# A change to a kernel

A Trainium2 kernel in raw Bass. Each change is traced through the code before it is run; then its result is given, and at the end why.

## The inputs

From the reference program:

~~~python
D_MODEL = 1024
BATCH = 1
SEQ = 512
DEPTH = 2
DEC_BATCH = 8
DEC_SEQ = 1
PAST_LEN = 2048
PAGE_SIZE = 128
N_META = 16
N_HEADS = 8
HEAD_DIM = 64
N_KV_HEADS = 4
GROUP = N_HEADS // N_KV_HEADS
ROT_DIM = HEAD_DIM // 4
ROPE_THETA = 500000.0
ATT_W = N_HEADS * HEAD_DIM
KV_W = N_KV_HEADS * HEAD_DIM
N_IDX_HEADS = 8
IDX_DIM = 64
IDX_ROT_DIM = IDX_DIM // 4
IDX_W_SCALE = (N_IDX_HEADS * IDX_DIM) ** -0.5
TOPK_MAX = 256
QBLOCK = 128
N_REC_HEADS = 4
REC_KEY_DIM = 128
REC_VAL_DIM = 128
REC_W = N_REC_HEADS * REC_KEY_DIM
REC_V = N_REC_HEADS * REC_VAL_DIM
REC_CHUNK = 64
D_FF = -(-8 * D_MODEL // (3 * 256)) * 256
EPS = 1e-6
SPLIT_SIZES = (ATT_W, KV_W, KV_W, N_IDX_HEADS * IDX_DIM, IDX_DIM, N_IDX_HEADS,
               REC_W, REC_W, REC_V, REC_V, D_MODEL, D_MODEL)
D_IN = sum(SPLIT_SIZES)
kernel_name = "meta_dsa_hgrn2_gated_hybrid_step"
_drawn_inputs = setup_inputs
def setup_inputs(seed: int = 0) -> dict:
    key = jax.random.key(seed)
    ks = jax.random.split(key, 24)
    f32 = jnp.float32
    n_pages = PAST_LEN // PAGE_SIZE
    n_pool = (DEC_BATCH * n_pages * 5) // 4
    def nrm(k, shape, scale):
        return jax.random.normal(k, shape, f32) * scale
    def gain(k, shape):
        return 1.0 + 0.01 * jax.random.normal(k, shape, f32)
    page_table = jax.random.permutation(ks[7], n_pool)[:DEC_BATCH * n_pages].reshape(DEC_BATCH, n_pages).astype(jnp.int32)
    return {
        "x_prompt": nrm(ks[0], (BATCH, SEQ, D_MODEL), 1.0),
        "x_sample": nrm(ks[1], (DEC_BATCH, DEC_SEQ, D_MODEL), 1.0),
        "cache_k": nrm(ks[2], (DEPTH, n_pool, PAGE_SIZE, N_KV_HEADS, HEAD_DIM), 1.0),
        "cache_v": nrm(ks[3], (DEPTH, n_pool, PAGE_SIZE, N_KV_HEADS, HEAD_DIM), 1.0),
        "cache_idx_k": nrm(ks[4], (DEPTH, n_pool, PAGE_SIZE, IDX_DIM), 1.0),
        "state_rec": nrm(ks[5], (DEPTH, DEC_BATCH, N_REC_HEADS, REC_KEY_DIM, REC_VAL_DIM), 0.5),
        "page_table": page_table,
        "meta_tokens": nrm(ks[6], (N_META, D_MODEL), 1.0),
        "w_in": nrm(ks[8], (DEPTH, D_MODEL, D_IN), D_MODEL ** -0.5),
        "norm_mix": gain(ks[9], (DEPTH, D_MODEL)),
        "q_norm": gain(ks[10], (DEPTH, HEAD_DIM)),
        "k_norm": gain(ks[11], (DEPTH, HEAD_DIM)),
        "lb_raw": nrm(ks[12], (DEPTH, REC_W), 0.1),
        "rec_norm": gain(ks[13], (DEPTH, REC_VAL_DIM)),
        "w_pa": nrm(ks[14], (DEPTH, ATT_W, D_MODEL), ATT_W ** -0.5),
        "w_pb": nrm(ks[15], (DEPTH, REC_V, D_MODEL), REC_V ** -0.5),
        "w_o": nrm(ks[16], (DEPTH, D_MODEL, D_MODEL), D_MODEL ** -0.5),
        "norm_ffn": gain(ks[17], (DEPTH, D_MODEL)),
        "w_gu": nrm(ks[18], (DEPTH, D_MODEL, 2 * D_FF), D_MODEL ** -0.5),
        "w_down": nrm(ks[19], (DEPTH, D_FF, D_MODEL), D_FF ** -0.5),
    }
def setup_inputs(seed=0):
    import zlib
    import numpy as np
    out = dict(_drawn_inputs(seed))
    spreads = {}
    factors = {'norm_mix': 4.014, 'q_norm': 8.0, 'k_norm': 5.218, 'rec_norm': 8.0, 'norm_ffn': 4.936}
    for name, (base, spread) in spreads.items():
        noise = np.random.default_rng([zlib.crc32(name.encode()), seed]).standard_normal(out[name].shape)
        drawn = base * np.exp(spread * noise) if base else spread * noise
        out[name] = __import__('jax').numpy.asarray(drawn.astype(out[name].dtype))
    for name, factor in factors.items():
        out[name] = (out[name] * factor).astype(out[name].dtype)
    return out
~~~

## The kernel

This version passes the check below. Parts that the changes do not touch are left out, as marked.

~~~python
def constants():
    import numpy as np
    P, T, TP = 128, 536, 528
    parts, where, at = [], {}, 0
    def add(name, a):
        nonlocal at
        full = np.zeros((P, a.shape[1]), np.float32)
        full[: a.shape[0]] = a
        where[name] = (at, a.shape[0], a.shape[1])
        parts.append(full)
        at += a.shape[1]
    i = np.arange(P)
# ... lines 13 to 16 left out
    for base in (0, 64):
# ... lines 18 to 48 left out
    for lev in range(7):
# ... lines 50 to 54 left out
def build(nc, t, out):
# ... lines 56 to 61 left out
    P = 128
    DEPTH, DM, DFF = 2, 1024, 2816
    NP, NB = 512, 8
    META = 16
    TP = NP + META
    T = TP + NB
    HT = T // 2
    KT = DM // P
# ... lines 70 to 74 left out
    TILES = [(128 * j, min(128, TP - 128 * j)) for j in range(5)]
# ... lines 76 to 79 left out
    HALVES = [64, 32, 16, 8, 4, 2, 1]
# ... lines 81 to 93 left out
    items = ["norm1"] + [("rope", n) for n in (12, 8, 9, 10, 11)]
    items += ["sample_w", "swapped_i", ("sumsq", 4), "index_weights", ("sumsq", 5), ("rope", 4), "new_key_dots",
              ("key_turn", 0)]
    for r in range(8):
        if r < 7:
            items.append(("key_turn", r + 1))
        items += [("key_dots", r)] + IN_ROUND.get(r, [])
    items += ["sample_v"] + [("tokens", j) for j in range(5)]
    items += ["new_score"]
    items += [("dots", j, h) for j in range(1, 5) for h in range(8)]
    items += ["ties", "starts"]
    BEHIND = {7: ["new_flag", ("slots", 0), ("slots", 1)], 8: [("slots", 2), ("slots", 3)], 13: [("sel_turn", 0)],
              14: [("sel_dots", 0), ("sel_turn", 1)], 15: [("sel_dots", 1), ("sel_turn", 2)],
              16: [("sel_dots", 2), ("sel_turn", 3)], 17: [("sel_dots", 3)], 18: ["sel_rows"], 20: ["sel_probs"],
              21: ["sel_pv"], 22: ["sel_swap"]}
    for n in sorted(BEHIND):
        items += BEHIND[n]
    for n in range(4):
# ... lines 112 to 120 stand in the diff
    items += ["rec_sums"] + [("rec_spread", h) for h in range(4)]
    items += ["norm2"]
    if len(items) % 2:
        items.append("none")
    ITEM = {name: n for n, name in enumerate(items)}
    ITEMS = len(items)
    csts, where = t["constants"], t["where"]
    ctx = ExitStack()
    with ctx:
        def sb(name, shape, dt=f32):
            return ctx.enter_context(nc.sbuf_tensor(name, shape, dt))
# ... lines 132 to 138 stand in the diff
        cst = sb("cst", [P, t["resident"]])
        level_mask = sb("level_mask", [P, 8, P], u8)
        params = sb("params", [P, DEPTH + 1, 27])
        par = sb("par", [P, 27])
        mix_gain = sb("mix_gain", [P, KT])
# ... lines 144 to 159 left out
        new_score = sb("new_score", [NB, 1])
# ... lines 161 to 164 left out
        flag = sb("flag", [NB, 1])
        row_base = sb("row_base", [P, 1])
        s_tok = sb("s_tok", [NB, 328])
        w_tok = sb("w_tok", [P, 5, 8])
        w_page = sb("w_page", [P, 8, 8])
        w_new = sb("w_new", [NB, 8, 8])
        swapped = sb("swapped", [P, 8, NB])
        q_idx = sb("q_idx", [P, P])
        q_sel = sb("q_sel", [P, 2, NB, 8])
        sc_page = sb("sc_page", [P, P + 1])
        new_tmp = sb("new_tmp", [NB, 64])
        sel_s = sb("sel_s", [P, 2, 64])
        sel_p = sb("sel_p", [64, 260])
        sel_c = sb("sel_c", [64, 4])
        sel_new = sb("sel_new", [64, 8])
        sel_pT = sb("sel_pT", [P, 192])
# ... lines 181 to 187 stand in the diff
                n *= d
            n *= 1 if dt == u8 else 4
            assert offset + n <= size, (name, offset + n, size)
            return nc.alloc_sbuf_tensor_at(name, shape, dt, offset=base + offset)
        TB = T * 4
        A = place("proj_att", [P, 13, T], 0)
        PB0 = 29248
        B = place("proj_rec", [P, 16, T], PB0)
# ... lines 196 to 198 left out
        o = PB0 + 16 * TB
        tok = place("tok", [P, 5, 584], o); o_tok = o; o += 5 * 584 * 4
        k_dup = place("k_dup", [P, 2, T], o); o += 2 * TB
        sc = place("sc", [P, 1680], o); o_sc = o; o += 1680 * 4
        ki_dup = place("ki_dup", [P, T], o); o_ss = o; o += TB
# ... lines 204 to 206 left out
        rnorm = place("rnorm", [P, T], o_ss + TB)
        k_sel = place("k_sel", [P, 16, 256], 6 * TB)
        v_sel = place("v_sel", [P, 16, 256], o_v)
        o_p = 6 * TB
# ... lines 211 to 217 left out
        slot_b = place("slot_b", [P, NB, 2, P], o_p + 6 * 544 + 2048)
        slot_x = place("slot_x", [P, 2, 2, 136], o_v)
        E = place("E", [P, 2, TP], o_ss)
        pT = place("pT", [P, 2, 5, P], o_ss + 2 * TP * 4)
        sel_turned = [place("sel_turned", [P, 512], o_ss)[:, :], state[:, :, :].rearrange("p a b -> p (a b)")]
        sq = place("sq", [P, 2, T], o_v)
        std = place("std", [P, T], o_v + 2 * TB)
        tmp = place("tmp", [P, 2, T], o_v + 3 * TB)
        rope = place("rope", [P, 2, T], o_v + 5 * TB)
        relu = place("relu", [P, 2, TP], o_v + 5 * TB)
# ... lines 228 to 234 stand in the diff
        rec_hl = place("rec_hl", [P, 2, 4, T], o_tok + 8 * TB, f32r)
        v_tok = place("v_tok", [P, 5, 512], o_tok + 8 * TB)
        decayed = place("decayed", [P, 2, 512], o_tok + 8 * TB + 10240)
        v_s = place("v_s", [NB, 512], o_tok + 8 * TB + 14336)
        k_s = place("k_s", [NB, 512], 8 * TB + 4 * TP * 4)
        o_A = o_tok + 16 * TB
        Asc = place("Asc", [P, 4, 512], o_A)
        Atail = place("Atail", [16, 4, 16], o_A + 8192)
        v_blk = place("v_blk", [NB, NB, P], o_A + 8448)
        merged = place("merged", [P, 2, KT, T], 0, f32r)
        att_f = place("att_f", [P, KT, T], KT * TB)
        gate_dram = nc.dram_tensor("gate_scratch", [KT, P, 2, T], f32)
        mix = place("mix", [P, 2, T], 18 * TB)
        hidden = place("hidden", [P, 2, 12, T], 0, f32r)
        silu = place("silu", [P, T], 24 * TB)
        act_f = place("act_f", [P, T], 25 * TB)
        x_rows = place("x_rows", [P, 5, DM], 0)
        y_rows = place("y_rows", [P, 2, DM], 12 * TB)
        level_f = place("level_f", [P, 8, P], 12 * TB)
        acc = [ctx.enter_context(nc.psum_tensor(f"acc{i}", [P, 2, 512], f32)) for i in range(2)]
        work = [ctx.enter_context(nc.psum_tensor(f"work{i}", [P, 1024], f32)) for i in range(2)]
        def gate_in(which, k):
            return normed[:, which, k, :].bitcast(f32)
# ... lines 258 to 274 left out
        S = {n: sem(n) for n in (
            "vector_order scalar_order gpsimd_order loads_ready x_landed x_ready par_ready squares squares_used "
            "normed_hi normed_lo square_sum rec_acted gate_acted silu_done up_scaled qk_squares qk_normed roped dup_landed ki_dup_landed rope_landed "
            "page_rows_ready pages_gathered0 pages_gathered1 index_done dots_done topk bounds_exp x_turned "
            "weights_ready count_ready count_done list_part mask_counts slots_ready flag_ready "
            "masks_ready setup rows_ready k_gathered0 k_gathered1 k_gathered2 k_gathered3 v_gathered row_mask exps probs att_hi att_lo q_sel_ready "
# ... lines 281 to 286 left out
        def wait(eng, name, L, per, n):
            eng.wait_ge(S[name], L * per + n)
        def hold(eng):
            eng.sem_inc(S["held"], 1)
        def slot_of(item):
            return ITEM[item] % 2
        def wait_filled(eng, L, item):
            eng.wait_ge(filled[ITEM[item] % 2], L * (ITEMS // 2) + ITEM[item] // 2 + 1)
            return work[ITEM[item] % 2][:, :]
# ... lines 296 to 320 left out
        def _(sync):
# ... lines 322 to 343 left out
            for l in range(DEPTH):
# ... lines 345 to 348 left out
                for at, src in ((16, t["q_norm"][l]), (17, t["k_norm"][l])):
                    for half in range(2):
                        sync.dma_start(params[64 * half:64 * half + 64, l, at:at + 1],
                                       src.rearrange("(p o) -> p o", o=1)).then_inc(S["loads_ready"], 16)
            with sync.Fori(0, DEPTH) as L:
                def load(u, q, slot, src, kt):
# ... lines 355 to 358 left out
                    sync.dma_start(raw[slot][:, 0:kt, :], src).then_inc(raw_ready[slot], 16)
# ... lines 360 to 364 left out
                for n, tile in enumerate(A_TILES):
# ... lines 366 to 373 left out
                    for i in range(4):
                        load(UC + g * 4 + i, UC // 4 + g, i,
                             cols(t["w_in"], g * 256 + 3656 + (i % 2) * 1024 + (i // 2) * P), KT)
                def load_merge(n):
# ... lines 378 to 389 stand in the diff
                hold(sync)
                kp, vp, kip, ksm, vsm, kism = out[2], out[3], out[4], out[6], out[7], out[8]
                for dst, lo, n in ((kp, 0, 256), (vp, 256, 256), (kip, 512, 64)):
                    d = dst[ds(L, 1), 0, :, :].rearrange("l t c -> (l t) c")
# ... lines 394 to 399 left out
                for h in range(4):
                    if h < 2:
                        wait(sync, "k_decayed", L, 1, 1)
                        hold(sync)
                        wait_filled(sync, L, "k_sample")
                        hold(sync)
                    else:
                        sync.wait_ge(S["s0_stored"], L * 64 + 16 * (h - 1))
                        hold(sync)
                        wait_filled(sync, L, ("rec_sample", h - 2))
                        hold(sync)
# ... lines 411 to 416 stand in the diff
                wait(sync, "state_ready", L, 20, 20)
                sync.dma_start(out[5][ds(L, 1), 0, :, :, :].rearrange("l h k v -> k (l h) v"), state[:, :, :])\
                    .then_inc(S["state_stored"], 16)
                hold(sync)
# ... lines 421 to 438 left out
            for j, (r0, n) in enumerate(TILES_ALL):
# ... lines 440 to 453 left out
        def _(pool):
            pool.wait_ge(S["par_ready"], 1)
            with pool.Fori(0, DEPTH) as L:
                def rest(u, slot, kt):
                    s = slot % 2
                    pool.wait_ge(hi_done, L * UNITS + u + 5)
                    pool.tensor_tensor(w_lo[s][:, 0:kt, :], raw[slot][:, 0:kt, :], w_hi[s][:, 0:kt, :].bitcast(f32),
                                       ALU.subtract).then_inc(lo_done, 1)
# ... lines 462 to 511 left out
                def gather(part):
                    src, dst, done = ((t["cache_k"], k_sel, f"k_gathered{part % 4}"),
# ... lines 514 to 528 left out
                pool.memset(Asc[:, :, :], 0.0).then_inc(S["scores_cleared"], 1)
                pool.memset(Atail[:, :, :], 0.0).then_inc(S["scores_cleared"], 1)
# ... lines 531 to 544 left out
        def _(pe):
            ident = C("ident")
            def transpose(dst, src):
                k = src.shape[0]
                return pe.transpose(dst, src, ident[0:k, 0:k])
# ... lines 550 to 558 left out
            with pe.Fori(0, DEPTH) as L:
                def begin(item):
                    pe.wait_ge(drained[slot_of(item)], L * (ITEMS // 2) + ITEM[item] // 2 + 1)
                    return work[slot_of(item)][:, :]
                def finish(mm, item):
                    mm.then_inc(filled[slot_of(item)], 1)
# ... lines 565 to 693 left out
                for j in range(1, 5):
                    r0, n = TILES[j]
# ... lines 696 to 799 left out
                def qk(h, j):
                    r0, n = TILES[j]
# ... lines 802 to 805 left out
                    kv, p0 = h // 2, 64 * (h % 2)
# ... lines 807 to 812 left out
                def turn(h, j):
                    r0, n = TILES[j]
# ... lines 815 to 822 left out
                def pv(n2, j):
                    r0, n = TILES[j]
                    ps = begin(("pv", n2, j))
# ... lines 826 to 832 left out
                    finish(mm, ("pv", n2, j))
# ... lines 834 to 843 left out
                            qk(2 * nn + 1, nj)
                        turn(2 * n2, j)
                        turn(2 * n2 + 1, j)
                        pv(n2, j)
# ... lines 848 to 881 stand in the diff
                    if h == 0:
                        wait_drained(pe, L, "k_sample")
                    wait(pe, "v_blk_ready", L, 4, h + 1)
                    for half in range(2):
                        mm = pe.matmul(ps[:, half * 512:(half + 1) * 512], k_s[:, h * P:(h + 1) * P],
                                       v_blk[:, half * 4:half * 4 + 4, :], start=True, stop=True)
                    finish(mm, ("rank1", h))
                def rec_sample(h):
                    ps = begin(("rec_sample", h))
                    wait(pe, "s0_ready", L, 32, 8 * h + 8)
                    for b in range(NB):
                        mm = pe.matmul(ps[:, b:b + 1], s0[:, h % 2, b, :], B[:, h, TP + b:TP + b + 1], start=True, stop=True)
                    finish(mm, ("rec_sample", h))
                for c in range(5):
                    r0, n = TILES[c]
                    ps = begin(("decayed", c))
                    wait(pe, "k_decayed", L, 1, 1)
                    for h in range(4):
                        mm = transpose(ps[0:n, h * P:(h + 1) * P], X1[:, h, r0:r0 + n])
                    finish(mm, ("decayed", c))
                    ps = begin(("rec_out", c))
                    wait(pe, "q_decayed", L, 1, 1)
                    wait(pe, "state_ready", L, 20, 4 * c) if c else wait(pe, "forget", L, 9, 9)
                    for h in range(4):
                        a = Asc[:, h, c * P:(c + 1) * P] if c < 4 else Atail[:, h, :]
# ... lines 907 to 919 left out
                wait(pe, "att_hi", L, 4, 4)
                wait(pe, "att_lo", L, 4, 4)
# ... lines 922 to 982 left out
        def _(act):
# ... lines 984 to 987 left out
            def gain_hi(k, gain):
                act.activation(normed[:, 0, k, :], x[:, k, :], ACT.Copy, scale=gain).then_inc(S["normed_hi"], 1)
# ... lines 990 to 997 left out
            act.activation(lb_tmp[:, 2:4, :], lb_tmp[:, 0:2, :], ACT.Exp).then_inc(S["bounds_exp"], 1)
# ... lines 999 to 1003 left out
            with act.Fori(0, DEPTH) as L:
                so = Order(act, S["scalar_order"], L, SCA)
                def drain_to(dst, item, func=ACT.Copy, src=None, **kw):
                    ps = wait_filled(act, L, item)
                    act.activation(dst, ps if src is None else src, func, **kw).then_inc(drained[slot_of(item)], 1)
                def root(item):
                    drain_to(halves(rnorm[:, :]), item, ACT.Sqrt, pair(work[slot_of(item)]), scale=1.0 / DM, bias=eps[:, 0:1])
# ... lines 1011 to 1024 left out
                def qk_square(m):
# ... lines 1026 to 1029 left out
                    act.activation(sq[:, m % 2, :], A[:, order[m], :], ACT.Square).then_inc(S["qk_squares"], 1)
                def head_root(m):
# ... lines 1032 to 1034 left out
                    drain_to(halves(std[:, :]), ("sumsq", n), ACT.Sqrt, pair(work[slot_of(("sumsq", n))]),
                             scale=1.0 / 64, bias=eps[:, 0:1])
                def key_turn(r):
                    if r >= 2:
                        wait_filled(act, L, ("key_dots", r - 2))
                    drain_to(idx_turned[:, r % 2, :], ("key_turn", r))
                def key_dots(r):
                    if r >= 2:
                        wait(act, "index_done", L, 9, r)
                    drain_to(idx_relu[:, r % 2, :], ("key_dots", r), ACT.Relu)
# ... lines 1045 to 1049 left out
                drain_to(s_tok[:, 256:328], "sample_w", src=work[slot_of("sample_w")][0:NB, 0:72])
                wait(act, "roped", L, 11, 1)
                act.dma_start(ki_dup[64:128, :], A[0:64, 12, :]).then_inc(S["ki_dup_landed"], 16)
                split_front(9)
                drain_to(swapped[:, 4:8, :].rearrange("p a b -> p (a b)"), "swapped_i",
                         src=work[slot_of("swapped_i")][:, 0:32])
# ... lines 1056 to 1059 left out
                drain_to(new_tmp[:, :], "new_key_dots", ACT.Relu, work[slot_of("new_key_dots")][0:NB, 0:64])
                key_turn(0)
                for r in range(8):
# ... lines 1063 to 1071 left out
                    for step in IN_ROUND.get(r, ()):
                        if step == "swapped_q":
                            drain_to(swapped[:, 0:4, :].rearrange("p a b -> p (a b)"), "swapped_q",
                                     src=work[slot_of("swapped_q")][:, 0:32])
# ... lines 1076 to 1081 left out
                    if r == 5:
                        wait(act, "roped", L, 11, 7)
                        for m in range(2):
                            act.dma_start(k_dup[0:64, m, :], A[64:128, 4 + m, :]).then_inc(S["dup_landed"], 16)
                            act.dma_start(k_dup[64:128, m, :], A[0:64, 4 + m, :]).then_inc(S["dup_landed"], 16)
                act.drain().then_inc(hi_done, 3)
                drain_to(s_tok[:, 0:256], "sample_v", src=work[slot_of("sample_v")][0:NB, 0:256])
                for j, (r0, n) in enumerate(TILES_ALL):
                    drain_to(tok[0:n, j, :], ("tokens", j), src=work[slot_of(("tokens", j))][0:n, 0:584])
# ... lines 1091 to 1099 left out
                for j in range(1, 5):
                    n = TILES[j][1]
                    for h in range(8):
# ... lines 1103 to 1106 left out
                        drain_to(relu_buf(m, n, w), ("dots", j, h), ACT.Relu, work[slot_of(("dots", j, h))][0:n, 0:w])
                        if m >= 4 and m % 4 == 0:
                            rec_unit(m // 4 - 1)
                def sel_turn(r):
# ... lines 1111 to 1116 left out
                    act.activation(sel_turned[1], ps[:, 512:1024], ACT.Copy).then_inc(drained[slot_of(("sel_turn", r))], 1)
# ... lines 1118 to 1146 left out
                for n2 in range(4):
                    for j in range(5):
                        n, w = TILES[j][1], WIDTH[j]
                        for s in range(2):
                            e = n2 * 10 + j * 2 + s
                            wait(act, "row_mask", L, 40, e + 1)
                            act.activation(E[0:n, s, 0:w], E[0:n, s, 0:w], ACT.Exp, bias=row_st[0:n, s, 1:2],
                                           accum_out=row_st[0:n, s, 2:3]).then_inc(S["exps"], 1)
                        for s in range(2):
                            h = 2 * n2 + s
                            ps = wait_filled(act, L, ("turn", h, j))
                            if j < 4:
                                act.activation(pT[:, s, 0:j + 1, 0:n], ps[:, 0:(j + 1) * P].rearrange("p (c t) -> p c t", t=P),
                                               ACT.Copy).then_inc(drained[slot_of(("turn", h, j))], 1)
                            else:
                                so(act.activation(pT[:, s, 0:4, 0:n], ps[:, 0:512].rearrange("p (c t) -> p c t", t=P)[:, :, 0:n],
                                                  ACT.Copy))
                                act.activation(pT[0:16, s, 4, 0:n], ps[0:16, 512:512 + n], ACT.Copy)\
                                    .then_inc(drained[slot_of(("turn", h, j))], 1)
                        r0 = TILES[j][0]
                        drain_to(A[:, n2, r0:r0 + n], ("pv", n2, j), src=work[slot_of(("pv", n2, j))][:, 0:n])
                for h in range(4):
                    wait(act, "forget", L, 9, 2 * h + 2)
                    act.activation(B[:, 4 + h, 0:TP], B[:, 4 + h, 0:TP], ACT.Ln).then_inc(S["log_forget"], 1)
                for n in range(4):
                    if n == 0:
                        wait_drained(act, L, ("pv", 3, 3))
                        hold(act)
                        wait_drained(act, L, ("pv", 3, 4))
                        hold(act)
# ... lines 1177 to 1204 stand in the diff
                    drain_to(decayed[0:n, c % 2, :], ("decayed", c), src=work[slot_of(("decayed", c))][0:n, 0:512])
                    ps = work[slot_of(("rec_out", c))][:, 0:512].rearrange("p (h t) -> p h t", t=P)[:, :, 0:n]
                    drain_to(B[:, 8:12, r0:r0 + n], ("rec_out", c), src=ps)
                    if c:
                        drain_to(B[:, 7 + c, TP:T], ("rec_sample", c - 1), src=work[slot_of(("rec_sample", c - 1))][:, 0:NB])
                wait_drained(act, L, ("rec_sample", 3))
                wait_drained(act, L, ("rec_sample", 2))
                def rec_square(h):
                    if h >= 2:
                        wait(act, "rec_squares_used", L, 2, h - 1)
                    act.activation(sq[:, h % 2, :], B[:, 8 + h, :], ACT.Square).then_inc(S["rec_squares"], 1)
# ... lines 1216 to 1220 left out
                drain_to(halves(std[:, :]), "rec_sums", ACT.Sqrt, pair(work[slot_of("rec_sums")]), scale=1.0 / P,
# ... lines 1222 to 1224 left out
                for h in range(4):
                    wait(act, "rec_f", L, 4, h + 1)
                    act.activation(rec_hl[:, 0, h, :], B[:, 8 + h, :], ACT.Copy).then_inc(S["rec_hi"], 1)
# ... lines 1228 to 1271 left out
            for j, (r0, n) in enumerate(TILES_ALL):
# ... lines 1273 to 1277 left out
                act.activation(y_rows[0:n, j % 2, :], work[j % 2][0:n, :], ACT.Copy).then_inc(S["y_ready"], 1)
# ... lines 1279 to 1281 left out
        def _(vec):
# ... lines 1283 to 1296 left out
            for l in range(2):
                TT(lb_tmp[:, l, :], raws[:, l, :], lb_tmp[:, 4, :], ALU.subtract).then_inc(S["setup"], 1)
# ... lines 1299 to 1308 left out
            TT(params[:, 0, 19:23], lb_tmp[:, 0, :], lb_tmp[:, 0, :], ALU.subtract).then_inc(S["setup"], 1)
            TT(lb_tmp[:, 4, :], lb_tmp[:, 0, :], lb_tmp[:, 1, :], ALU.add).then_inc(S["setup"], 1)
            vec.wait_ge(S["setup"], 12)
            TT(params[:, 1, 19:23], lb_tmp[:, 4, :], lb_tmp[:, 0, :], ALU.subtract).then_inc(S["setup"], 1)
# ... lines 1313 to 1336 left out
            with vec.Fori(0, DEPTH) as L:
                vo = Order(vec, S["vector_order"], L, VEC)
                def drain_ins(ins, item):
                    ins.then_inc(drained[slot_of(item)], 1)
# ... lines 1341 to 1365 left out
                def rope_tile(n):
# ... lines 1367 to 1371 left out
                    drain_ins(TT(halves(tmp[0:rows, m % 2, :]), pair(ps)[0:rows], halves(rope[0:rows, 1, :]), ALU.mult),
                              ("rope", n))
                def qk_norm(n):
# ... lines 1375 to 1378 left out
                    STT(A[:, n, :], A[:, n, :], gain, std[:, :], ALU.mult, ALU.mult).then_inc(S["qk_normed"], 1)
                def key_score(r):
# ... lines 1381 to 1385 left out
                    vec.tensor_reduce(sc_page[:, r * 16:r * 16 + 16], buf, AX.X, ALU.add).then_inc(S["index_done"], 1)
# ... lines 1387 to 1405 left out
                drain_ins(STT(w_page[:, :, :], ps[:, 0:8].unsqueeze(1).broadcast_to((P, 8, 8)), IDX_SCALE,
# ... lines 1407 to 1419 left out
                vec.tensor_reduce(new_score[:, :], new_tmp[:, :], AX.X, ALU.add).then_inc(S["index_done"], 1)
# ... lines 1421 to 1439 left out
                for p0 in (0, 64):
                    s = p0 // 64
                    for side in range(2):
                        src = (A if side == s else swapped)[p0:p0 + 64]
                        src = src[:, s:4:2, TP:T] if side == s else src[:, s:4:2, :]
# ... lines 1445 to 1458 left out
                drain_ins(TT(sc_page[:, P:P + 1], ps[:, 0:1], C("not_last"), ALU.add), "new_score")
# ... lines 1460 to 1489 left out
                for j in range(1, 5):
# ... lines 1491 to 1508 left out
                    r0 = TILES[j][0]
# ... lines 1510 to 1516 left out
                vec.tensor_reduce(counts[:, 0:1], above[:, :], AX.X, ALU.add).then_inc(S["mask_counts"], 1)
                vec.tensor_reduce(counts[:, 1:2], equal[:, :], AX.X, ALU.add).then_inc(S["mask_counts"], 1)
# ... lines 1519 to 1526 left out
                drain_ins(TT(ties_left[:, :], ties_left[:, :], ps[:, 3:4], ALU.subtract), "ties")
# ... lines 1528 to 1532 left out
                vec.tensor_reduce(counts[:, 0:1], above[:, :], AX.X, ALU.add).then_inc(S["mask_counts"], 1)
# ... lines 1534 to 1551 left out
                drain_ins(vec.tensor_copy(lists[:, 136:137], ps[:, 0:1]), "starts")
# ... lines 1553 to 1562 left out
                for half in range(2):
                    TT(slot_b[:, :, half, :], slot_o[:, half:half + 1, :].broadcast_to((P, NB, P)),
                       C("page_row").unsqueeze(2).broadcast_to((P, NB, P)), ALU.mult).then_inc(S["slots_ready"], 1)
                hold(vec)
                next_part()
                def new_flag():
                    ps = wait_filled(vec, L, "new_flag")
                    drain_ins(vec.tensor_copy(flag[:, :], ps[0:NB, 0:1]), "new_flag")
                def pick(r):
# ... lines 1572 to 1579 left out
                    drain_ins(TT(slot_x[:, :, :, :], slot_x[:, :, :, :], got[:, :, :, 0:136], ALU.mult), ("slots", r))
# ... lines 1581 to 1593 left out
                def sel_dots(r):
                    ps = wait_filled(vec, L, ("sel_dots", r))
                    dst = sel_s[:, :, :].rearrange("p a (b c) -> p (a b) c", c=8)[:, 4 * r:4 * r + 4, :]
                    drain_ins(TT(dst, ps[:, 0:32].rearrange("p (a c) -> p a c", c=8),
# ... lines 1598 to 1604 left out
                def sel_rows():
# ... lines 1606 to 1608 left out
                    drain_ins(vec.tensor_copy(sel_p[:, 0:256], ps[0:64, 0:256]), "sel_rows")
# ... lines 1610 to 1626 left out
                def sel_probs():
                    ps = wait_filled(vec, L, "sel_probs")
                    vo(vec.tensor_copy(sel_pT[:, 0:128], ps[:, 0:128]))
                    drain_ins(vec.tensor_copy(sel_pT[0:NB, 128:192], ps[0:NB, 128:192]), "sel_probs")
                def sel_pv():
                    ps = wait_filled(vec, L, "sel_pv")
                    drain_ins(vec.tensor_copy(sel_o[:, :, :, :].rearrange("p a b c -> p (a b c)"), ps[:, 0:64]), "sel_pv")
                    wait_drained(vec, L, "sel_pv")
                def sel_swap():
                    ps = wait_filled(vec, L, "sel_swap")
                    pso = ps[:, 0:64].rearrange("p (a b c) -> p a b c", a=2, b=NB)
                    for s in range(2):
                        for side in range(2):
                            src = (sel_o[:, :, :, :] if side == s else pso)[64 * side:64 * side + 64, :, :, 2 * s + side]
                            vec.tensor_copy(A[64 * side:64 * side + 64, s:4:2, TP:T], src).then_inc(S["att_ready"], 1)
                    vec.drain().then_inc(drained[slot_of("sel_swap")], 1)
# ... lines 1643 to 1713 left out
                for h in range(4):
                    TS(B[:, 4 + h, :], B[:, 4 + h, :], par[:, 23 + h:24 + h], par[:, 19 + h:20 + h], ALU.mult, ALU.add)\
                        .then_inc(S["forget"], 1)
                    wait(vec, "forget", L, 9, 2 * h + 1)
                    TS(K[:, h, :], B[:, 4 + h, :], -1.0, 1.0, ALU.mult, ALU.add).then_inc(S["forget"], 1)
                vec.wait_ge(S["state_stored"], L * 16 + 16)
                vec.memset(state[:, :, :], 0.0).then_inc(S["forget"], 1)
                for h in range(4):
                    wait(vec, "log_forget", L, 4, h + 1)
                    for r0, n in TILES:
                        lf = B[:, 4 + h, r0:r0 + n]
                        vec.tensor_tensor_scan(lf, C("ones")[:, 0:n], lf, 0.0, ALU.mult, ALU.add)\
# ... lines 1726 to 1776 stand in the diff
                        .then_inc(S["v_blk_ready"], 1)
                wait_drained(vec, L, "v_sample")
                make_v_blk(0)
                for c in range(5):
# ... lines 1781 to 1786 left out
                    vec.drain().then_inc(drained[slot_of(("state", c))], 1)
                    if c < 4:
                        ps = wait_filled(vec, L, ("rank1", c))
                        vec.wait_ge(S[f"s0_landed{c % 2}"], L * 32 + 16 * (c // 2) + 16)
                        for b in range(NB):
                            STT(s0[:, c % 2, b, :], s0[:, c % 2, b, :], B[:, 4 + c, TP + b:TP + b + 1],
                                ps[:, b * P:(b + 1) * P], ALU.mult, ALU.add).then_inc(S["s0_ready"], 1)
                        vec.drain().then_inc(drained[slot_of(("rank1", c))], 1)
# ... lines 1795 to 1812 left out
                for h in range(4):
# ... lines 1814 to 1816 left out
                    vec.drain().then_inc(drained[slot_of(("rec_spread", h))], 1)
# ... lines 1818 to 1917 left out
~~~

## The check

Each version is built for the chip and then run in the instruction-level simulator with its race detector on. The run must end, and the outputs must be finite and agree with the reference within bounds. A version can fail by a data race, a semaphore race, a deadlock, NaN or inf, wrong values, a read of memory that it has not written, or a refusal by the build. The simulator fills memory that was never written with NaN and refuses most reads of bytes that still belong to an earlier tile. The race detector takes semaphore waits and drains, with what follows from them, as order. Queue order serves between TensorE's matmuls and transposes, except in the row-tile case below; on another engine it does not order a compute instruction's write after an earlier compute instruction's read, whatever the distance. It also counts as data races, when nothing orders them, two engines on one PSUM bank and 32-partition quadrant, reads included; two matmuls from different row tiles of one tiling mode into one bank and quadrant; and two Pool instructions in which different Q7 cores both read or both write the same 16 partitions, the cores being counted from each operand's start partition. A wait on an engine's compute instruction covers its earlier compute instructions. Most reads of SBUF or PSUM bytes last written under another tensor's name are refused, padding included.

## Change 1, to the kernel above

~~~diff
--- before.py
+++ after.py
@@ -112,9 +112,11 @@
         for j in range(5):
             items += [("turn", 2 * n, j), ("turn", 2 * n + 1, j), ("pv", n, j)]
     LEVELS = [7, 0, 1, 2, 3, 4, 5, 6]
-    turns = [("v_turn", c) for c in range(5)] + ["v_sample", "k_sample"]
+    TURNS = {0: [("v_turn", 0), ("v_turn", 1), ("v_turn", 2)], 1: [("v_turn", 3)], 2: [("v_turn", 4)], 3: ["v_sample"],
+             4: ["k_sample"]}
     for n, lev in enumerate(LEVELS):
-        items += [("level", lev, 0), ("level", lev, 1)] + ([("level_tail", lev)] if lev >= 3 else []) + turns[n:n + 1]
+        items += [("level", 7, 0), ("level", 7, 1)] if lev == 7 else [("level", lev)]
+        items += ([("level_tail", lev)] if lev >= 3 else []) + TURNS.get(n, [])
     for c in range(5):
         items += [("decayed", c), ("rec_out", c), ("state", c)]
         items += ([("rank1", c)] if c < 4 else []) + ([("rec_sample", c - 1)] if c else [])
@@ -132,7 +134,6 @@
         def sem(name):
             return ctx.enter_context(nc.semaphore(name))
         x = sb("x", [P, KT, T])
-        normed = sb("normed", [P, 2, KT, T], f32r)
         raw = [sb(f"raw{i}", [P, 8, P]) for i in range(4)]
         w_hi = [sb(f"w_hi{i}", [P, 8, P], f32r) for i in range(2)]
         w_lo = [sb(f"w_lo{i}", [P, 8, P], f32r) for i in range(2)]
@@ -181,7 +182,10 @@
         sel_o = sb("sel_o", [P, 2, NB, 4])
         row_st = sb("row_st", [P, 2, 4])
         base = (nc.sbuf_base + 63) // 64 * 64
+        base_n = base
+        base += 2 * KT * T * 4
         size = nc.sbuf_usable_end - base
+        normed = nc.alloc_sbuf_tensor_at("normed", [P, 2, KT, T], f32r, offset=base_n)
         def place(name, shape, offset, dt=f32):
             n = 1
             for d in shape[1:]:
@@ -228,7 +232,8 @@
         X1 = place("X1", [P, 4, TP], 0)
         K = place("K", [P, 4, T], 4 * TB)
         X0 = place("X0", [P, 4, TP], 8 * TB)
-        X = [X0, X1]
+        X2 = nc.alloc_sbuf_tensor_at("X2", [P, 4, TP], f32, offset=base_n + KT * TB)
+        X = [X0, X1, X2]
         s0 = place("s0", [P, 2, NB, P], 4 * TB)
         gate_out = place("gate_out", [P, 2, T], o_ss + 2 * TB)
         att_hl = place("att_hl", [P, 2, 4, T], o_tok, f32r)
@@ -378,12 +383,13 @@
                     load(UP + n, UP // 4 + n // 4, n % 4, cols(t["w_pb"] if n >= KT else t["w_pa"], n % KT * P, 0, 4), 4)
                 for n in range(4):
                     load_merge(n)
+                def gate_return(e):
+                    sync.dma_start(normed[:, e, :, :].bitcast(f32), gate_dram[:, :, e, :].rearrange("g p t -> p g t"))\
+                        .then_inc(S[f"gate_back{e}"], 16)
                 for e in range(2):
                     sync.wait_ge(S[f"gate_spilled{e}"], L * 128 + 128)
                 hold(sync)
-                for e in range(2):
-                    sync.dma_start(normed[:, e, :, :].bitcast(f32), gate_dram[:, :, e, :].rearrange("g p t -> p g t"))\
-                        .then_inc(S[f"gate_back{e}"], 16)
+                gate_return(0)
                 wait_drained(sync, L, ("tokens", 4))
                 hold(sync)
                 wait_drained(sync, L, ("tokens", 3))
@@ -411,6 +417,10 @@
                     sync.dma_start(s0[:, h % 2, :, :],
                                    t["state_rec"][ds(L, 1), :, h, :, :].rearrange("l b k v -> k (l b) v"))\
                         .then_inc(S[f"s0_landed{h % 2}"], 16)
+                    if h == 1:
+                        wait(sync, "q_decayed", L, 1, 1)
+                        hold(sync)
+                        gate_return(1)
                     if h >= 1:
                         store_state(sync, L, h - 1)
                 store_state(sync, L, 3)
@@ -848,34 +858,41 @@
                 for place_no, lev in enumerate(LEVELS):
                     if lev < 7:
                         wait(pe, "lev_ready", L, 14, 2 * lev + 2)
-                        left = right = X[lev % 2]
+                        hold(pe)
+                        left = right = X[lev % 3]
+                        ps, hs = begin(("level", lev)), HALVES[lev]
+                        for m in range(16):
+                            h, c = m // 4, m % 4
+                            late = right[:, h, c * P:(c + 1) * P].rearrange("p (b t) -> p b t", t=2 * hs)[:, :, hs:]
+                            mm = pe.matmul(ps[:, m * 64:(m + 1) * 64].rearrange("p (b t) -> p b t", t=hs),
+                                           left[:, h, c * P:(c + 1) * P], late, start=True, stop=True)
+                        finish(mm, ("level", lev))
                     else:
                         wait(pe, "forget", L, 9, 8)
                         left, right = K, B
-                    for hp in range(2):
-                        ps = begin(("level", lev, hp))
-                        for m in range(8):
-                            h, c = 2 * hp + m // 4, m % 4
-                            mm = pe.matmul(ps[:, m * P:(m + 1) * P], left[:, h, c * P:(c + 1) * P],
-                                           right[:, h, c * P:(c + 1) * P], start=True, stop=True)
-                        finish(mm, ("level", lev, hp))
+                        for hp in range(2):
+                            ps = begin(("level", lev, hp))
+                            for m in range(8):
+                                h, c = 2 * hp + m // 4, m % 4
+                                mm = pe.matmul(ps[:, m * P:(m + 1) * P], left[:, h, c * P:(c + 1) * P],
+                                               right[:, h, c * P:(c + 1) * P], start=True, stop=True)
+                            finish(mm, ("level", lev, hp))
                     if lev >= 3:
                         ps = begin(("level_tail", lev))
                         for h in range(4):
                             mm = pe.matmul(ps[0:16, h * 16:h * 16 + 16], left[:, h, 512:528], right[:, h, 512:528],
                                            start=True, stop=True)
                         finish(mm, ("level_tail", lev))
-                    if place_no < 5:
-                        r0, n = TILES[place_no]
-                        ps = begin(("v_turn", place_no))
-                        for h in range(4):
-                            mm = transpose(ps[0:n, h * P:(h + 1) * P], B[:, 8 + h, r0:r0 + n])
-                        finish(mm, ("v_turn", place_no))
-                    elif place_no < 7:
-                        name, src = (("v_sample", B[:, 8:12, TP:T]), ("k_sample", K[:, :, TP:T]))[place_no - 5]
+                    for name in TURNS.get(place_no, ()):
                         ps = begin(name)
-                        for h in range(4):
-                            mm = transpose(ps[0:NB, h * P:(h + 1) * P], src[:, h, :])
+                        if name[0] == "v_turn":
+                            r0, n = TILES[name[1]]
+                            for h in range(4):
+                                mm = transpose(ps[0:n, h * P:(h + 1) * P], B[:, 8 + h, r0:r0 + n])
+                        else:
+                            src = B[:, 8:12, TP:T] if name == "v_sample" else K[:, :, TP:T]
+                            for h in range(4):
+                                mm = transpose(ps[0:NB, h * P:(h + 1) * P], src[:, h, :])
                         finish(mm, name)
                 def rank1(h):
                     ps = begin(("rank1", h))
@@ -1177,28 +1194,33 @@
                     wait(act, "att_ready", L, 4, 4)
                     act.wait_ge(S["tok_stored"], L * 144 + 144)
                     act.activation(att_hl[:, 0, n, :], A[:, n, :], ACT.Copy).then_inc(S["att_hi"], 1)
+                def v_drain(c):
+                    n = TILES[c][1]
+                    drain_to(v_tok[0:n, c, :], ("v_turn", c), src=work[slot_of(("v_turn", c))][0:n, 0:512])
                 for lev, hs in enumerate(HALVES):
                     w = 512 if hs >= 16 else TP
                     wait(act, "lev_diff", L, 14, 2 * lev + 2)
-                    act.activation(X[lev % 2][:, :, 0:w], X[lev % 2][:, :, 0:w], ACT.Exp).then_inc(S["lev_exp"], 1)
-                    if lev < 5:
-                        n = TILES[lev][1]
-                        drain_to(v_tok[0:n, lev, :], ("v_turn", lev), src=work[slot_of(("v_turn", lev))][0:n, 0:512])
-                    elif lev == 5:
+                    act.activation(X[lev % 3][:, :, 0:w], X[lev % 3][:, :, 0:w], ACT.Exp).then_inc(S["lev_exp"], 1)
+                    if lev == 0:
+                        for c in range(3):
+                            v_drain(c)
+                    elif lev in (1, 2):
+                        v_drain(lev + 2)
+                    elif lev == 3:
                         drain_to(v_s[:, :], "v_sample", src=work[slot_of("v_sample")][0:NB, 0:512])
-                    else:
+                    elif lev == 4:
                         drain_to(k_s[:, :], "k_sample", src=work[slot_of("k_sample")][0:NB, 0:512])
                 wait(act, "decay_sum", L, 20, 20)
-                wait_filled(act, L, ("level_tail", 5))
+                wait_filled(act, L, ("level_tail", 4))
                 so(act.activation(last_decay[:, :, 0:4], B[:, 4:8, 0:512].rearrange("p h (c t) -> p h c t", t=P)[:, :, :, P - 1],
                                   ACT.Exp))
                 so(act.activation(last_decay[:, :, 4:5], B[:, 4:8, TP - 1:TP], ACT.Exp))
-                act.activation(X1[:, :, :], B[:, 4:8, 0:TP], ACT.Exp).then_inc(S["decay_last"], 1)
-                wait(act, "q_decayed", L, 1, 1)
                 for c, (r0, n) in enumerate(TILES):
                     for h in range(4):
                         act.activation(X1[:, h, r0:r0 + n], B[:, 4 + h, r0:r0 + n], ACT.Exp, scale=-1.0,
                                        bias=B[:, 4 + h, r0 + n - 1:r0 + n]).then_inc(S["k_exp"], 1)
+                wait_filled(act, L, ("level_tail", 5))
+                act.activation(X2[:, :, :], B[:, 4:8, 0:TP], ACT.Exp).then_inc(S["decay_last"], 1)
                 for c, (r0, n) in enumerate(TILES):
                     if c >= 2:
                         wait_filled(act, L, ("state", c - 2))
@@ -1726,51 +1748,68 @@
                             .then_inc(S["decay_sum"], 1)
                 wait(vec, "decay_sum", L, 20, 20)
                 vo.settle()
-                def level_scores(lev, hp):
-                    ps = wait_filled(vec, L, ("level", lev, hp))
+                def diagonal(hp):
+                    ps = wait_filled(vec, L, ("level", 7, hp))
                     hold(vec)
                     drain_ins(vec.copy_predicated(
                         Asc[:, 2 * hp:2 * hp + 2, :].rearrange("p h (c t) -> p (h c) t", t=P),
-                        level_mask[:, lev:lev + 1, :].broadcast_to((P, 8, P)),
-                        ps[:, :].rearrange("p (c t) -> p c t", t=P)), ("level", lev, hp))
-                    if hp == 1 and lev >= 3:
-                        ps = wait_filled(vec, L, ("level_tail", lev))
-                        hold(vec)
-                        drain_ins(vec.copy_predicated(Atail[:, :, :], level_mask[0:16, lev:lev + 1, 0:16].broadcast_to((16, 4, 16)),
-                                                      ps[0:16, 0:64].rearrange("p (h t) -> p h t", t=16)),
-                                  ("level_tail", lev))
-                for lev, hs in enumerate(HALVES):
-                    w = 512 if hs >= 16 else TP
-                    xv = X[lev % 2][:, :, 0:w].rearrange("p h (b c) -> p h b c", c=2 * hs)
-                    if lev == 1:
-                        wait(vec, "att_lo", L, 4, 4)
-                        hold(vec)
-                    bv = B[:, 4:8, 0:w].rearrange("p h (b c) -> p h b c", c=2 * hs)
-                    qv = B[:, 0:4, 0:w].rearrange("p h (b c) -> p h b c", c=2 * hs)
-                    kv = K[:, :, 0:w].rearrange("p h (b c) -> p h b c", c=2 * hs)
+                        level_mask[:, 7:8, :].broadcast_to((P, 8, P)),
+                        ps[:, :].rearrange("p (c t) -> p c t", t=P)), ("level", 7, hp))
+                def tail_scores(lev):
+                    ps = wait_filled(vec, L, ("level_tail", lev))
+                    hold(vec)
+                    drain_ins(vec.copy_predicated(Atail[:, :, :], level_mask[0:16, lev:lev + 1, 0:16].broadcast_to((16, 4, 16)),
+                                                  ps[0:16, 0:64].rearrange("p (h t) -> p h t", t=16)),
+                              ("level_tail", lev))
+                def level_scores(lev):
+                    hs = HALVES[lev]
+                    ps = wait_filled(vec, L, ("level", lev))
+                    hold(vec)
+                    late = level_mask[:, lev, :].rearrange("p (b t) -> p b t", t=2 * hs)[:, :, hs:]
+                    drain_ins(vec.copy_predicated(
+                        Asc[:, :, :].rearrange("p h (c b t) -> p (h c) b t", c=4, t=2 * hs)[:, :, :, hs:],
+                        late.unsqueeze(1).broadcast_to((P, 16, 64 // hs, hs)),
+                        ps[:, :].rearrange("p (m b t) -> p m b t", m=16, t=hs)), ("level", lev))
+                    if lev >= 3:
+                        tail_scores(lev)
+                def level_views(lev):
+                    hs, w = HALVES[lev], (512 if HALVES[lev] >= 16 else TP)
+                    return [src[:, :, 0:w].rearrange("p h (b c) -> p h b c", c=2 * hs)
+                            for src in (X[lev % 3], B[:, 4:8, :], B[:, 0:4, :], K)] + [hs, w]
+                def level_diff(lev):
+                    xv, bv, qv, kv, hs, w = level_views(lev)
                     mid = bv[:, :, :, hs - 1:hs].broadcast_to((P, 4, w // (2 * hs), hs))
                     TT(xv[:, :, :, hs:], bv[:, :, :, hs:], mid, ALU.subtract).then_inc(S["lev_diff"], 1)
                     TT(xv[:, :, :, 0:hs], mid, bv[:, :, :, 0:hs], ALU.subtract).then_inc(S["lev_diff"], 1)
-                    if lev >= 1:
-                        level_scores(lev - 1, 0)
-                    else:
-                        for n in range(4):
-                            wait(vec, "att_hi", L, 4, n + 1)
-                            TT(att_hl[:, 1, n, :], A[:, n, :], att_hl[:, 0, n, :].bitcast(f32), ALU.subtract)\
-                                .then_inc(S["att_lo"], 1)
-                        wait(vec, "scores_cleared", L, 2, 2)
-                        level_scores(7, 0)
+                def level_product(lev):
+                    xv, bv, qv, kv, hs, w = level_views(lev)
                     wait(vec, "lev_exp", L, 7, lev + 1)
                     TT(xv[:, :, :, hs:], xv[:, :, :, hs:], qv[:, :, :, hs:], ALU.mult).then_inc(S["lev_ready"], 1)
                     TT(xv[:, :, :, 0:hs], xv[:, :, :, 0:hs], kv[:, :, :, 0:hs], ALU.mult).then_inc(S["lev_ready"], 1)
-                    level_scores(lev - 1 if lev else 7, 1)
+                level_diff(0)
+                for n in range(4):
+                    wait(vec, "att_hi", L, 4, n + 1)
+                    TT(att_hl[:, 1, n, :], A[:, n, :], att_hl[:, 0, n, :].bitcast(f32), ALU.subtract)\
+                        .then_inc(S["att_lo"], 1)
+                wait(vec, "att_lo", L, 4, 4)
+                hold(vec)
+                level_diff(1)
+                wait(vec, "scores_cleared", L, 2, 2)
+                diagonal(0)
+                diagonal(1)
+                tail_scores(7)
+                level_product(0)
+                for lev in range(1, 7):
+                    if lev < 6:
+                        level_diff(lev + 1)
+                    level_product(lev)
+                    level_scores(lev - 1)
                 wait(vec, "lev_ready", L, 14, 14)
-                wait(vec, "decay_last", L, 1, 1)
-                TT(B[:, 0:4, 0:TP], X1[:, :, :], B[:, 0:4, 0:TP], ALU.mult).then_inc(S["q_decayed"], 1)
-                level_scores(6, 0)
-                level_scores(6, 1)
                 wait(vec, "k_exp", L, 20, 20)
                 TT(X1[:, :, :], X1[:, :, :], K[:, :, 0:TP], ALU.mult).then_inc(S["k_decayed"], 1)
+                level_scores(6)
+                wait(vec, "decay_last", L, 1, 1)
+                TT(B[:, 0:4, 0:TP], X2[:, :, :], B[:, 0:4, 0:TP], ALU.mult).then_inc(S["q_decayed"], 1)
                 def make_v_blk(h):
                     TT(v_blk[:, :, :], v_s[:, h * P:(h + 1) * P].unsqueeze(1).broadcast_to((NB, NB, P)),
                        C("ident")[0:8, 0:8].unsqueeze(2).broadcast_to((NB, NB, P)), ALU.mult)\
~~~

### Trace

1. Hunks in order.
- Items: `("level", lev, hp)` pairs for lev 0 to 6 become one `("level", lev)`; the transposes move by `TURNS`. 28 entries become 21.
- `normed` leaves `sb` and is placed at `base_n`; `base` grows by 2·KT·T·4.
- `X2` is added over `normed[:, 1]`; `X` has three members.
- Sync: `gate_return(0)` stays, `gate_return(1)` moves behind `q_decayed` at h == 1.
- PE: levels 0 to 6 use 16 matmuls of 64 columns into one work slot; turns follow `TURNS`; a `hold(pe)` is added.
- ScalarE: `X[lev % 3]`, new drain places, `k_exp` before `decay_last`, which now goes to X2.
- VectorE: `level_diff` runs one level ahead, scores run one level behind, and `k_decayed` precedes `q_decayed`.

2. Space and addresses. `normed` is 2·8·536·4 = 34304 bytes, equal to 536·64, so removing it from `sb` and adding it to `base` leaves `base` and `size` as they were. X2 is 4·528·4 = 8448 bytes at `base_n` + 17152, inside `normed[:, 1]`, which is 17152 bytes long. It touches no placed tensor.

3. Slots. Numbering from the first level item: 0 L7.0, 1 L7.1, 2 tail7, 3 to 5 v_turn 0 to 2, 6 L0, 7 v_turn3, 8 L1, 9 v_turn4, 10 L2, 11 v_sample, 12 L3, 13 tail3, 14 k_sample, 15 L4, 16 tail4, 17 L5, 18 tail5, 19 L6, 20 tail6, 21 decayed0, 22 rec_out0. The PE loop emits the same order: level, tail, then `TURNS.get(place_no)`. The total changes by 7, so the parity of `len(items)` flips. The line `if len(items) % 2: items.append("none")` covers the count, but who fills and drains "none" is in lines left out, so nothing is concluded from that.

4. Can the engines stall on each other? First trips: VectorE does diff 0, the `att_lo` work and diff 1, then drains items 0, 1, 2. PE needs item 1 for v_turn0, item 2 for v_turn1, and item 3 for v_turn2. ScalarE passes `lev_diff` 2, exponentiates X0 (`lev_exp` 1) and drains 3, 4, 5. Product 0 gives `lev_ready` 2, and PE fills item 6 after item 4.
ScalarE at lev 1 passes `lev_diff` 4, already met, and drains item 7. VectorE does diff 2, product 1, scores 0, draining item 6. PE then fills 8 and 9.

5. Middle trip, lev 4. k_sample (14) needs item 12 drained. That drain is `level_scores(3)` in the lev 4 trip, behind diff 5 and product 4. Product 4 wants `lev_exp` 5, which ScalarE gives before its k_sample wait, on `lev_diff` 10 from diff 4 in the lev 3 trip. No cycle. Level 4 (15) then needs 13, tail 4 (16) needs 14.
Last trip: product 6 needs `lev_exp` 7, given on `lev_diff` 14 from diff 6. Scores 5 drain 17 and 18, and PE fills 19 and 20. ScalarE passes tail 4 and writes `k_exp`, then passes tail 5 and writes X2. VectorE takes `k_exp`, scores 6, `decay_last`. decayed0 needs 19 and rec_out0 needs 20, both drained by then. The chain ends.

6. Are the drained counts ambiguous, since ScalarE and VectorE both increment them? Within one slot item n+2 is begun only after item n is drained, so increments are ordered through PE's `begin`. `lev_diff`, `lev_exp` and `lev_ready` each have one incrementing engine.

7. Rotation of three X buffers. diff 3 writes X0 after `level_scores(0)` has waited for PE's level 0; diff 4 writes X1 after scores 1; diff 5 writes X2 after scores 2; diff 6 writes X0 after scores 3 and tail 3. PE itself waited for `lev_ready`, which covers both products and the earlier Exp. X1's first write follows `wait(vec, "att_lo", L, 4, 4)`, needed because X1 covers A[0:4].
Level 2 writes only 512 columns of X2; level 5 writes 528 before tail 5 reads 512:528.

8. Does X2 overwrite `normed[:, 1]` while projections still read it? The first write is diff 2. VectorE has by then waited on `att_hi`; ScalarE raised that after `tok_stored` 144. The token stores are issued by sync behind the waits on `gate_spilled0` and `gate_spilled1`, the same waits under which the earlier version's DMA overwrote these bytes without a race. That order reaches VectorE through `tok_stored`.

9. Return of the second gate. Sync waits `q_decayed`, whose TT reads X2 after `decay_last`; `decay_last` is behind tail 5, PE's last X2 read. The DMA writes all of `normed[:, 1]`, so no stale X2 name remains there. Does sync block something `q_decayed` needs? It needs only level work and ScalarE, not s0 or state stores, so no cycle. The consumers of `gate_back1` are in lines left out; the PE's merge waits stand after the recurrence loop.

10. The end order. X1 is reused for `k_exp` after tail 4 is filled, the last PE read of X1. `k_decayed` multiplies by K after `k_exp` 20. s0 overlays K: sync waits `k_decayed` and k_sample filled, and no K read comes later. X0, still read for level 6, lies at 8·TB and above, clear of s0. The write of B[0:4] follows `lev_ready` 14, which covers VectorE's own reads, and level 7 and tail 7 filled cover PE's.

11. Earlier v and k drains. v_drain 0 to 2 come after `lev_diff` 2, so VectorE's earlier use of those bytes is covered, and PE's reads of E and pT precede the filled v_turn. `k_s` starts at 17152 + 8448 = 25600, exactly where X0 ends, and ends at 27648, below PB0. PE waits k_sample drained in `rank1`.

12. Are the new operands right? Level lev: out `m*64` columns, b = 64/hs, t = hs; rhs is the late halves of a 128-column block, the same shape. Sixteen outputs of 64 fill 1024 columns, and none crosses 512. Each has `start=True`; the Trainium skill (PSUM) says `first_mm` clears bits, not data, and columns are disjoint.
Rows are keys, columns queries; late columns hold the q product and early the k product, so a level's pairs all have late queries. The mask view takes the same late columns, and Asc is viewed as 16 blocks × b × hs in the same (h, c) order.
Three free dimensions appear in the copy, as in the printed level TTs; one input is PSUM. Early columns are left alone, and Asc was cleared before `diagonal`.

13. Successive copies into Asc: level 5's drain precedes level 6's fill through item 17 to 19, and likewise tails. `rec_out` waits `q_decayed`, issued after `level_scores(6)`, and tail 6 is drained before slot 22 opens. The extra `hold(pe)` only increments `held`, as on other engines. The number of `so` and `vo` calls is unchanged.

14. Weighing: no slot cycle, uncovered overlap or shape mismatch emerges. The riskiest new access is X2 over `normed[:, 1]`, closed before by `tok_stored` behind `gate_spilled`, and after by `wait(sync, "q_decayed", L, 1, 1)`. What remains is the unseen handling of "none" and builder limits on the predicated copy. The forecast is a pass.

Verdict before the run: it passes the check (chance of passing: 82 in 100).

### Result

The version passed the check. It also gave the right result on a Trainium2 chip.

## Why change 1 passed

A near version deadlocked:

~~~text
DeadlockException: Deadlock detected!
simulate(): machine quiescent with 26 timeline(s) still parked — deadlock:
  core 0 I-12981: parked on SemWait { wait: SyncWait { sync_type: semaphore, id: 179, ant_name: Some("lev_exp"), wait_mode: sem_ge_reg, wait_value: None, wait_reg: Some("DVE_tmp_12978") }, receive_overhead_ns: 7 }
  core 0 I-1569: parked on SemWait { wait: SyncWait { sync_type: semaphore, id: 104, ant_name: Some("hi_done"), wait_mode: sem_ge_reg, wait_value: None, wait_reg: Some("Pool_tmp_1566") }, receive_overhead_ns: 35 }
[cut]
~~~

From that version to this one:

~~~diff
--- before.py
+++ after.py
@@ -1200,10 +1200,10 @@
                 for lev, hs in enumerate(HALVES):
                     w = 512 if hs >= 16 else TP
+                    wait(act, "lev_diff", L, 14, 2 * lev + 2)
+                    act.activation(X[lev % 3][:, :, 0:w], X[lev % 3][:, :, 0:w], ACT.Exp).then_inc(S["lev_exp"], 1)
                     if lev == 0:
                         for c in range(3):
                             v_drain(c)
-                    wait(act, "lev_diff", L, 14, 2 * lev + 2)
-                    act.activation(X[lev % 3][:, :, 0:w], X[lev % 3][:, :, 0:w], ACT.Exp).then_inc(S["lev_exp"], 1)
-                    if lev in (1, 2):
+                    elif lev in (1, 2):
                         v_drain(lev + 2)
                     elif lev == 3:
@@ -1797,7 +1797,7 @@
                 wait(vec, "scores_cleared", L, 2, 2)
                 diagonal(0)
-                level_product(0)
                 diagonal(1)
                 tail_scores(7)
+                level_product(0)
                 for lev in range(1, 7):
                     if lev < 6:
~~~

The riskiest point is the two-slot `work` rotation. Counting from the first level item, ("level", 7, 1) is item 1, `v_turn` 0 is item 3 in the same slot, and `begin` on item 3 waits until item 1 is drained by `diagonal(1)`.

In the near version ScalarE ran `v_drain(0)` before the Exp that raises `lev_exp`, and VectorE ran `level_product(0)`, which waits for `lev_exp` 1, before `diagonal(1)`. VectorE therefore waited for ScalarE, ScalarE for PE to fill item 3, and PE for VectorE to drain item 1. The message shows I-12981 parked on `lev_exp` through `DVE_tmp_12978`, which fits `level_product(0)`. It prints no wait value, and the rest of the cycle follows from the code. The Pool wait on `hi_done` is likely a consequence.

Here the Exp comes first, and `diagonal(0)`, `diagonal(1)`, `tail_scores(7)` come before `level_product(0)`. Either reordering alone would open this cycle (not run). The rule comes from the code: with two slots, item n+2 needs item n drained, and each queue stops at its first unmet wait.

The other risk, X2 over `normed[:, 1]`, ends safely because `gate_return(1)` waits for `q_decayed`.

The trace in hindsight. Step 4 decided it: diagonals and tail drained as items 0, 1, 2, `lev_exp` 1 raised before items 3, 4, 5 are drained. That is exactly the order the near version lacked. 

Recounted: 28 items become 21; X2 takes 8448 bytes; X0 ends at byte 25600, where `k_s` begins; `k_sample` is item 14 and needs item 12.

Step 8 rests on left-out lines for where `tok_stored` is raised, step 9 for the consumers of `gate_back1`, step 3 for "none". The result settles these in the simulator, and settles the builder's acceptance of the predicated copy.

To carry over. When a change reorders work over two rotating PSUM slots, number the items in issue order and check, for each engine, that no wait placed before a drain of item n depends on item n+2 being filled.
